# A change to a kernel

A Trainium2 kernel in raw Bass. Each change is traced through the code before it is run; then its result is given, and at the end why.

## The inputs

From the reference program:

~~~python
D_MODEL = 2048
BATCH = 1
SEQ = 512
DEPTH = 1
NORM_EPS = 1e-6
SSD_D_INNER = D_MODEL
SSD_HEAD_DIM = 64
SSD_N_HEADS = SSD_D_INNER // SSD_HEAD_DIM
SSD_D_STATE = 128
SSD_N_GROUPS = 8
SSD_CONV_WIDTH = 4
SSD_CONV_DIM = SSD_D_INNER + 2 * SSD_N_GROUPS * SSD_D_STATE
SSD_CHUNK = 128
HG_D = D_MODEL
HG_N_HEADS = 16
HG_K_DIM = HG_D // HG_N_HEADS
HG_V_DIM = HG_D // HG_N_HEADS
HG_KEY_TOTAL = HG_N_HEADS * HG_K_DIM
HG_VAL_TOTAL = HG_N_HEADS * HG_V_DIM
HG_CHUNK = 64
PEER_HEADS = 8
PEER_N_KEYS = 128
PEER_N_EXPERTS = PEER_N_KEYS * PEER_N_KEYS
PEER_TOPK = 16
PEER_D_QUERY = 256
PEER_D_HALF = PEER_D_QUERY // 2
PEER_TOKEN_BLOCK = 128
IN_SIZES = (SSD_D_INNER, SSD_CONV_DIM, SSD_N_HEADS, HG_KEY_TOTAL, HG_KEY_TOTAL, HG_VAL_TOTAL, HG_D, D_MODEL, D_MODEL)
IN_DIM = SSD_D_INNER + SSD_CONV_DIM + SSD_N_HEADS + 2 * HG_KEY_TOTAL + HG_VAL_TOTAL + HG_D + 2 * D_MODEL
kernel_name = 'hybrid_ssd_hgrn2_peer_block'
_drawn_inputs = setup_inputs
def setup_inputs(seed: int = 0) -> dict:
    key = jax.random.key(seed)
    ks = jax.random.split(key, 24)
    f32 = jnp.float32
    nrm = lambda k, shp, sc: jax.random.normal(k, shp, f32) * sc
    dt0 = jnp.exp(jax.random.uniform(ks[5], (DEPTH, SSD_N_HEADS), f32, np.log(1e-3), np.log(1e-1)))
    return {
        'x': jax.random.normal(ks[0], (BATCH, SEQ, D_MODEL), f32),
        'norm_mix_w': 1.0 + nrm(ks[1], (DEPTH, D_MODEL), 0.02),
        'w_in': nrm(ks[2], (DEPTH, D_MODEL, IN_DIM), D_MODEL ** -0.5),
        'ssd_conv_w': nrm(ks[3], (DEPTH, SSD_CONV_WIDTH, SSD_CONV_DIM), SSD_CONV_WIDTH ** -0.5),
        'ssd_conv_b': nrm(ks[4], (DEPTH, SSD_CONV_DIM), 0.02),
        'ssd_dt_bias': dt0 + jnp.log(-jnp.expm1(-dt0)),
        'ssd_a_log': jnp.log(jax.random.uniform(ks[6], (DEPTH, SSD_N_HEADS), f32, 1.0, 16.0)),
        'ssd_d': 1.0 + nrm(ks[7], (DEPTH, SSD_N_HEADS), 0.1),
        'ssd_norm_w': 1.0 + nrm(ks[8], (DEPTH, SSD_D_INNER), 0.02),
        'hg_lb': nrm(ks[9], (DEPTH + 1, HG_KEY_TOTAL), 0.1),
        'hg_norm_w': 1.0 + nrm(ks[10], (DEPTH, HG_V_DIM), 0.02),
        'w_ssd_br': nrm(ks[11], (DEPTH, SSD_D_INNER, D_MODEL), SSD_D_INNER ** -0.5),
        'w_hg_br': nrm(ks[12], (DEPTH, HG_D, D_MODEL), HG_D ** -0.5),
        'w_out': nrm(ks[13], (DEPTH, D_MODEL, D_MODEL), D_MODEL ** -0.5),
        'norm_ffn_w': 1.0 + nrm(ks[14], (DEPTH, D_MODEL), 0.02),
        'peer_w_q': nrm(ks[15], (DEPTH, D_MODEL, PEER_HEADS * PEER_D_QUERY), D_MODEL ** -0.5),
        'peer_sub_keys': nrm(ks[16], (DEPTH, PEER_HEADS, 2, PEER_N_KEYS, PEER_D_HALF), PEER_D_HALF ** -0.5),
        'peer_u': nrm(ks[17], (DEPTH, PEER_N_EXPERTS, D_MODEL), D_MODEL ** -0.5),
        'peer_v': nrm(ks[18], (DEPTH, PEER_N_EXPERTS, D_MODEL), PEER_HEADS ** -0.5),
        'final_norm_w': 1.0 + nrm(ks[19], (D_MODEL,), 0.02),
    }
def setup_inputs(seed=0):
    import zlib
    import numpy as np
    out = dict(_drawn_inputs(seed))
    spreads = {}
    factors = {'ssd_norm_w': 31.002,
     'hg_lb': 5.271,
     'hg_norm_w': 44.831,
     'final_norm_w': 24.684,
     'norm_ffn_w': 16.513}
    for name, (base, spread) in spreads.items():
        noise = np.random.default_rng([zlib.crc32(name.encode()), seed]).standard_normal(out[name].shape)
        drawn = base * np.exp(spread * noise) if base else spread * noise
        out[name] = __import__('jax').numpy.asarray(drawn.astype(out[name].dtype))
    for name, factor in factors.items():
        out[name] = (out[name] * factor).astype(out[name].dtype)
    return out
~~~

## The kernel

This version passes the check below. Parts that the changes do not touch are left out, as marked.

~~~python
from contextlib import ExitStack, contextmanager
import numpy as np
import concourse.bass as bass
from concourse import mybir
F32 = mybir.dt.float32
F32R = mybir.dt.float32r
U32 = mybir.dt.uint32
ALU = mybir.AluOpType
ACT = mybir.ActivationFunctionType
AX_X = mybir.AxisListType.X
EXP_LN_SET = "natural_log_exp_and_others"
EXP_TANH_SET = "exp_and_others"
P = 128
T = 512
D = 2048
KT = D // P
CH = 128
# ... lines 18 to 21 left out
HPG = SSD_HEADS // SSD_GROUPS
# ... lines 23 to 30 left out
PEER_HEADS = 8
KEYS = 128
TOPK = 16
GT = 32
HK = PEER_HEADS * TOPK
PIECE = 4
OWN = CH
# ... lines 38 to 77 left out
        def sem(name):
            made.append(held.enter_context(nc.semaphore(f"{stage}_{name}")))
            return made[-1]
# ... lines 81 to 88 left out
class Weights:
    def __init__(self, nc, ctx):
        self.sent_gelu = ctx.enter_context(nc.sbuf_tensor("sent_gelu", [P, 2, REST], F32, side="right"))[:]
        with nc.sbuf_tensor("gate_table", [P, 2 * KEYS * GT], F32, side="right") as table:
            self.table = table
        sb = lambda n, s, dt=F32: ctx.enter_context(nc.sbuf_tensor(f"weights_{n}", s, dt, side="right"))[:]
        self.gelu, self.w = sb("gelu", [P, VGROUP, REST]), sb("w", [P, VGROUP, REST])
        self.gate = sb("gate", [P, MADE // GT, VGROUP, GT])
        self.gate_added = sb("gate_added", [P, VGROUP, ADDED])
        self.high0, self.low0 = sb("high0", [P, VGROUP, REST], F32R), sb("low0", [P, VGROUP, REST], F32R)
    def load(self, sp, scratch, g, landed):
        sp.dma_start(self.gelu, scratch["gelu"][ds(VGROUP * g, VGROUP)].rearrange("a p t -> p a t")
                     ).then_inc(landed, 16)
        sp.dma_start(self.gate, scratch["gates"][:, :, ds(VGROUP * g, VGROUP)].rearrange("b i j t -> i b j t")
                     ).then_inc(landed, 16)
        sp.dma_start(self.gate_added, scratch["gates_added"][:, ds(VGROUP * g, VGROUP)]).then_inc(landed, 16)
    def weigh(self, vec):
        by_block = lambda x: x[:, :, 0:MADE].rearrange("p j (b t) -> p j b t", t=GT)
        vec.tensor_tensor(by_block(self.w), by_block(self.gelu), self.gate.rearrange("p b j t -> p j b t"), ALU.mult)
        return vec.tensor_tensor(self.w[:, :, MADE:REST], self.gelu[:, :, MADE:REST], self.gate_added, ALU.mult)
class Sent:
    def __init__(self, nc, ctx, until_mixed):
        sem = lambda n: ctx.enter_context(nc.semaphore(f"sent_{n}"))
        self.box = until_mixed.enter_context(nc.sbuf_tensor("sent_box", [P, 4, T], F32))
        self.y_ssd, self.y_hg, self.mix_s = sem("y_ssd"), sem("y_hg"), sem("mix_s")
# ... lines 114 to 120 stand in the diff
    def __init__(self, nc, ctx, box, into):
        sem = lambda n: ctx.enter_context(nc.semaphore(f"mixed_{n}"))
        self.raw = ctx.enter_context(nc.sbuf_tensor("mixed_raw", [P, 2, PIECE, T], F32))
        self.pairs = self.raw[:].rearrange("p a (b k) t -> p (a b) k t", k=2)
        self.last, (self.high, self.low) = box[:, 2], into
        self.landed = [sem(f"landed{i}") for i in range(4)]
        self.y_landed = {stage: [sem(f"{stage}_y{i}") for i in range(2)] for stage in ("mix_s", "mix_h")}
        self.high_ready, self.low_ready = sem("high_ready"), sem("low_ready")
# ... lines 129 to 131 left out
    def load(self, sp, src, i):
        tiles = slice(2 * i, min(2 * i + 2, KT - 1))
        sp.dma_start(self.pairs[:, i % 4, 0:tiles.stop - tiles.start],
                     src[tiles].rearrange("k p t -> p k t")).then_inc(self.landed[i % 4], 16)
    def split_high(self, nc, act, i):
        count = min(2, KT - 1 - 2 * i)
        act.wait_ge(self.landed[i % 4], 16 * (i // 4) + 16)
        nc.scalar.activation(self.high[:, 2 * i:2 * i + count], self.pairs[:, i % 4, 0:count],
                             ACT.Copy).then_inc(self.high_ready, 1)
    def split_low(self, nc, dve, i):
        count = min(2, KT - 1 - 2 * i)
        tiles = slice(2 * i, 2 * i + count)
        dve.wait_ge(self.high_ready, i + 1)
        nc.vector.tensor_tensor(self.low[:, tiles], self.pairs[:, i % 4, 0:count], self.high[:, tiles].bitcast(F32),
                                ALU.subtract).then_inc(self.low_ready, 1)
class Border:
# ... lines 148 to 150 left out
    def enter(self, engine, ring):
        if self.stage > 0:
            engine.wait_ge(self.left, self.ENGINES * self.stage)
            engine.wait_ge(ring.used, ring.base + 2)
# ... lines 155 to 158 left out
class Ring:
    def __init__(self, nc, ctx):
        sb = lambda n, dt: ctx.enter_context(nc.sbuf_tensor(f"ring_{n}", [P, 2, D], dt))
        sem = lambda n: ctx.enter_context(nc.semaphore(f"ring_{n}"))
        self.handover, self.border = Handover(), Border(nc, ctx)
        self.raw, self.high, self.low = sb("raw", F32), sb("high", F32R), sb("low", F32R)
        self.landed = [sem("landed0"), sem("landed1")]
        self.high_ready, self.low_ready, self.used = sem("high_ready"), sem("low_ready"), sem("used")
        self.base = 0
def load_tile(sp, ring, slot, tile, n):
    sp.wait_ge(ring.low_ready, ring.base + n - 1)
# ... lines 170 to 179 left out
def split_high(nc, act, ring, slot, n, pair):
    act.wait_ge(ring.landed[slot], 16 * pair + (8 * ring.base + 16))
    act.wait_ge(ring.used, ring.base + n + 1)
    nc.scalar.activation(ring.high[:, slot], ring.raw[:, slot], ACT.Copy).then_inc(ring.high_ready, 1)
# ... lines 184 to 191 left out
def product(nc, out, high, low, x_high, x_low, steps=range(KT), tokens=slice(0, T),
            wait_piece=None, wait_low=None):
    def low_step(k):
        return nc.tensor.matmul(out, low[:, k * P:(k + 1) * P], x_high[:, k, tokens], start=False, stop=(k == KT - 1),
                                skip_group_check=True)
    for k in steps:
        if wait_piece is not None and k % PIECE == 0:
            wait_piece(k // PIECE + 1)
        m = slice(k * P, (k + 1) * P)
        nc.tensor.matmul(out, high[:, m], x_high[:, k, tokens], start=(k == 0), stop=False, skip_group_check=True)
        nc.tensor.matmul(out, high[:, m], x_low[:, k, tokens], start=False, stop=False, skip_group_check=True)
        if wait_low is None:
            last = low_step(k)
    if wait_low is not None:
        wait_low()
        for k in steps:
            last = low_step(k)
    return last
def low_of(pe, ring, n):
    return lambda: pe.wait_ge(ring.low_ready, ring.base + n + 1)
def normed_pieces(vec, dve, x, w, rstd, h, scaled, high_done, low_done, steps, turned=None):
# ... lines 213 to 221 left out
def start_stage(nc, dram, ring, x, shared, eps, rstd):
    with ExitStack() as ctx:
        sem = ctx.enter_context(ring.handover.semaphores(nc, "start"))
        squares = ctx.enter_context(nc.sbuf_tensor("start_squares", [P, KT, T], F32))
        mean = ctx.enter_context(nc.psum_tensor("start_mean", [P, T], F32))
        landed = [sem(f"landed{q}") for q in range(4)]
        ones_landed, rest_landed, eps_ready = sem("ones_landed"), sem("rest_landed"), sem("eps_ready")
        squared, paired, summed, logged = sem("squared"), sem("paired"), sem("summed"), sem("logged")
        QUARTER = KT // 4
# ... lines 231 to 268 left out
                    last = nc.tensor.matmul(mean[:], shared["ones"][:], squares[:, q * QUARTER + k],
                                            start=(q == 0 and k == 0), stop=(q == 3 and k == QUARTER // 2 - 1))
            last.then_inc(summed, 1)
        @block.vector
        def _(dve):
            nc.vector.memset(eps, EPS).then_inc(eps_ready, 1)
            for q in range(4):
                first = slice(q * QUARTER, q * QUARTER + QUARTER // 2)
# ... lines 277 to 287 left out
def ssd_stage(nc, dram, ring, sent, h, const, streams, norm_mix_w, in_rstd, sums_dram, y_out, gates_out, following):
    G = SSD_GROUPS
    with ExitStack() as ctx:
        sb = lambda n, s, dt=F32: ctx.enter_context(nc.sbuf_tensor(f"sb_ssd_{n}", s, dt))
        ps = lambda n, s: ctx.enter_context(nc.psum_tensor(f"ssd_{n}", s, F32))
        sem = ctx.enter_context(ring.handover.semaphores(nc, "ssd"))
# ... lines 294 to 306 left out
        mixed = sb("mixed", [P, HPG, CH])
# ... lines 308 to 313 left out
        rstd = in_rstd
# ... lines 315 to 327 left out
        norm_w = sb("norm_w", [P, KT])
        acc = [ps(f"acc{i}", [P, T]) for i in range(2)]
# ... lines 330 to 338 left out
        acc_read = sem("acc_read")
# ... lines 340 to 356 left out
        summed = sem("summed")
# ... lines 358 to 440 left out
        def _(act):
# ... lines 442 to 456 left out
            def rooted_squares(f):
                act.wait_ge(summed, f + 1)
                chain.after(nc.scalar.activation(rstd[:], ps_squares[:], ACT.Ln, bias=const["eps"],
                                                 scale=1.0 / (2 * P)))
                nc.scalar.activation(rstd[:], rstd[:], ACT.Exp, scale=-0.5).then_inc(rooted, 1)
            def body(u, proj, comp, fin, first=False):
                p, f = u - 1, u - 2
                for s in range(SSD_TILES):
# ... lines 465 to 482 left out
                    if early(u, s):
# ... lines 484 to 489 left out
                        nc.scalar.activation(half_tanh[:, i % 2], acc[s % 2][:], ACT.Tanh,
                                             scale=0.5).then_inc(gate_read, 1)
# ... lines 492 to 511 left out
        def _(pe):
            def dt_step(k):
                o = ps_y[0][0:2 * SSD_HEADS]
                nc.tensor.matmul(o, wdt_parts[:, k], h[0][:, k], start=(k == 0), stop=False, skip_group_check=True)
                return nc.tensor.matmul(o, wdt_parts[:, k], h[1][:, k], start=False, stop=(k == KT - 1),
                                        skip_group_check=True)
# ... lines 518 to 559 left out
            def part_b(p, c):
# ... lines 561 to 565 left out
                for head in range(HPG):
# ... lines 567 to 570 left out
                    if c > 0:
                        last = nc.tensor.matmul(o, state[:, head], c_dec[:, head], start=False, stop=True,
                                                skip_group_check=True)
# ... lines 574 to 592 left out
                            last = nc.tensor.matmul(ps_squares[:], const["ones"], y_sq[:, t],
                                                    start=(t == 0), stop=(t == 1))
# ... lines 595 to 821 left out
def hg_stage(nc, dram, ring, sent, h, const, y_out, gates_out, added, following, mixed, y_ssd):
# ... lines 823 to 825 left out
    with ExitStack() as ctx:
        sb = lambda n, s, dt=F32: ctx.enter_context(nc.sbuf_tensor(f"sb_hg_{n}", s, dt))
        ps = lambda n, s: ctx.enter_context(nc.psum_tensor(f"hg_{n}", s, F32))
        sem = ctx.enter_context(ring.handover.semaphores(nc, "hg"))
# ... lines 830 to 833 left out
        norm_w = sb("norm_w", [P, 1])
# ... lines 835 to 856 left out
        ones = sb("ones", [P, P], F32R)
        ones_rounded, sq_rounded, sq_split = sem("ones_rounded"), sem("sq_rounded"), sem("sq_split")
        rstd = sb("rstd", [P, T])
        o_norm, last_tanh = sent.box[:, 2], sent.box[:, 3]
        acc = [ps(f"acc{i}", [P, T]) for i in range(2)]
# ... lines 862 to 875 left out
        acc_read = sem("acc_read")
# ... lines 877 to 888 left out
        squared, summed, rooted = sem("squared"), sem("summed"), sem("rooted")
# ... lines 890 to 955 left out
        def _(act):
# ... lines 957 to 962 left out
            def body(u, proj, comp, fin):
                p, e = u - 1, u - 2
                def next_high(s):
                    n = HG_TILES * u + s
                    split_high(nc, act, ring, (s + 1) % 2, n + 1, 2 * u + (s + 1) // 2)
# ... lines 968 to 1124 left out
        def _(dve):
# ... lines 1126 to 1166 left out
                    ins = vec.tensor_tensor_scan(b[:, tok], const["ones"][:, 0:CH], b[:, tok], 0.0,
                                                 ALU.mult, ALU.add)
# ... lines 1169 to 1208 left out
            def later(x, w, j):
# ... lines 1210 to 1329 left out
def branches_stage(nc, dram, ring, sent, h, y_ssd, y_hg, gates_s, mix_s, mix, pieces):
    with ExitStack() as ctx:
        sb = lambda n, s, dt=F32: ctx.enter_context(nc.sbuf_tensor(f"sb_mix_{n}", s, dt))
        sem = ctx.enter_context(ring.handover.semaphores(nc, "mix"))
        acc = [ctx.enter_context(nc.psum_tensor(f"mix_acc{i}", [P, T], F32)) for i in range(2)]
# ... lines 1335 to 1342 left out
def mix_branch(nc, block, sem, buffers, acc_free, name, w, ring, sent, h, y_src, prior, dst, following, pieces, gates=None,
               split=None, y_next=None):
    y_raw = pieces.raw
    y_high, y_low, before, half_tanh, acc = buffers
    sem_of = lambda n: sem(f"{name}_{n}")
    box = 0 if prior is None else 2
    mixed, gate = sent.box[:, box], sent.box[:, box + 1]
# ... lines 1350 to 1519 left out
    def _(dve):
# ... lines 1521 to 1524 left out
        def low(n):
            dve.wait_ge(ring.high_ready, ring.base + n + 1)
            nc.vector.tensor_tensor(ring.low[:, n % 2], ring.raw[:, n % 2], ring.high[:, n % 2].bitcast(F32),
                                    ALU.subtract).then_inc(ring.low_ready, 1)
        dve.wait_ge(ring.low_ready, ring.base + 1)
        low(1)
        for i in range(KT // PIECE):
# ... lines 1532 to 1535 left out
            nc.vector.tensor_tensor(y_low[:, piece], y_raw[:, i % 2], y_high[:, piece].bitcast(F32),
                                    ALU.subtract).then_inc(y_low_ready, 1)
        low(3)
        def late_body(n):
# ... lines 1540 to 1543 left out
            dve.wait_ge(ring.used, ring.base + n + late + 3)
            dve.wait_ge(stored, 16 * n)
            nc.vector.tensor_tensor(mixed, acc[n % 2][:], gate, ALU.mult).then_inc(mixed_ready, 1)
        def body(n, slot=0, product_at=None, first=False, last=False):
# ... lines 1548 to 1555 left out
            dve.wait_ge(ring.used, ring.base + (2 * n + 4 if product_at is None else product_at + 3))
            if not first:
                dve.wait_ge(stored, 16 * n)
            product_done = nc.vector.tensor_tensor(mixed, acc[1 if product_at is None else slot][:], gate, ALU.mult)
            if prior is None:
                product_done.then_inc(mixed_ready, 1)
            else:
                chain.after(product_done)
                dve.wait_ge(before_landed, 16 * n + 16)
                nc.vector.tensor_tensor(mixed, mixed, before[:], ALU.add).then_inc(mixed_ready, 1)
        for n in range(PAIRS):
            body(n, slot=n, product_at=PAIRS + n, first=n == 0)
        per = 0 if prior is None else 1
        with dve.Fori(PAIRS, late - 1) as n:
# ... lines 1570 to 1572 left out
        body(late - 1, last=split is not None)
        for n in range(late, KT):
            late_body(n)
        if split is not None:
# ... lines 1577 to 1583 stand in the diff
        m_high, m_low = mixed.high, mixed.low
        acc = [ctx.enter_context(nc.psum_tensor(f"out_acc{i}", [P, T], F32)) for i in range(2)]
        x_landed, added = sem("x_landed"), sem("added")
        square = sb("square", [P, 2, T])
# ... lines 1588 to 1593 stand in the diff
        def _(sp):
            ring.border.enter(sp, ring)
            sp.dma_start(x_mid[:], dram["x_t"]).then_inc(x_landed, 16)
            with sp.Fori(1, KT // 2) as i:
# ... lines 1598 to 1600 left out
            load_ahead(sp, ring, KT, following)
# ... lines 1602 to 1608 left out
        def _(act):
            ring.border.enter(act, ring)
            nc.scalar.preload_act_table_set(EXP_LN_SET)
            for i in range(mixed.AHEAD + 2, mixed.TILES):
                mixed.split_high(nc, act, i)
            nc.scalar.activation(m_high[:, KT - 1], mixed.last, ACT.Copy).then_inc(mixed.high_ready, 1)
            split_high(nc, act, ring, 1, 1, 0)
            def square_of(n, slot):
                act.wait_ge(added, n + 3)
                act.wait_ge(summed, n + 1)
                nc.scalar.activation(square[:, slot], x_mid[:, ds(n, 1)].rearrange("p a t -> p (a t)"),
                                     ACT.Square).then_inc(squared, 1)
            split_high(nc, act, ring, 0, 2, 1)
            square_of(0, 0)
            with act.Fori(1, KT // 2) as i:
# ... lines 1624 to 1630 stand in the diff
            nc.scalar.activation(rstd, rstd, ACT.Exp, scale=-0.5)
            ring.border.leave(act)
        @block.tensor
        def _(pe):
            def project(n, slot):
                pe.wait_ge(ring.high_ready, ring.base + n + 1)
                pe.wait_ge(added, n + 1)
                product(nc, acc[slot][:], ring.high[:, slot], ring.low[:, slot], m_high, m_low,
                        wait_low=low_of(pe, ring, n)).then_inc(ring.used, 1)
            pe.wait_ge(ring.low_ready, ring.base + 1)
            for i in range(mixed.TILES + 1):
                pe.wait_ge(mixed.low_ready, i + 1)
                last = product(nc, acc[0][:], ring.high[:, 0], ring.low[:, 0], m_high, m_low,
# ... lines 1644 to 1654 stand in the diff
            nc.vector.nop().then_inc(added, 2)
            nc.vector.nop().then_inc(summed, 2)
            for i in range(mixed.AHEAD, mixed.TILES):
                mixed.split_low(nc, dve, i)
            dve.wait_ge(mixed.high_ready, mixed.TILES + 1)
            nc.vector.tensor_tensor(m_low[:, KT - 1], mixed.last, m_high[:, KT - 1].bitcast(F32),
                                    ALU.subtract).then_inc(mixed.low_ready, 1)
            dve.wait_ge(x_landed, 16)
            def add(n, s):
                dve.wait_ge(ring.used, ring.base + n + 3)
                x = x_mid[:, ds(n, 1)].rearrange("p a t -> p (a t)")
                nc.vector.tensor_tensor(x, x, acc[s][:], ALU.add).then_inc(added, 1)
            def add_square(n, s):
                dve.wait_ge(squared, n + 1)
                dve.wait_ge(summed, n + 2)
                nc.vector.tensor_tensor(total[:], total[:], square[:, s], ALU.add).then_inc(summed, 1)
            add(0, 0)
# ... lines 1672 to 1682 stand in the diff
def gather(pool, rows, table, row_of, k, slot):
    return pool.indirect_dma_start(rows[0:OWN, slot], None, table,
                                   bass.IndirectOffsetOnAxis(ap=row_of[0:OWN, k:k + 1], axis=0))
def route_stage(nc, dram, ring, sent, h, x, norm_w, rstd, const, scratch, row_of, weight, weights, following):
    with ExitStack() as ctx:
        sb = lambda n, s, dt=F32: ctx.enter_context(nc.sbuf_tensor(f"sb_rt_{n}", s, dt))
        ps = lambda n, s: ctx.enter_context(nc.psum_tensor(f"rt_{n}", s, F32))
        sem = ctx.enter_context(ring.handover.semaphores(nc, "rt"))
        HEADS = PEER_HEADS
        FIRST = 4 * HEADS
        BEFORE = 2 * HEADS
# ... lines 1694 to 1703 left out
        table = weights.table[:].rearrange("p (b j t) -> p b j t", b=2, j=KEYS)
# ... lines 1705 to 1731 left out
        query = carve(2, T)
# ... lines 1733 to 1738 left out
        half_at = carve(NC, TOPK).bitcast(U32)
        half_pos = carve(NC, TOPK)
        hit = pair
        best = carve(NC, PEER_HEADS, TOPK)
        total = carve(NC, PEER_HEADS)
        chosen = carve(2, NC, PEER_HEADS, TOPK)
        added_place = carve(LOTS, HK)
        acc = [ps(f"acc{i}", [P, T]) for i in range(2)]
        ps_score = [ps(f"score{i}", [P, NC, KEYS]) for i in range(2)]
        ps_gate = [ps(f"gate{i}", [P, T]) for i in range(BANKS)]
        acc_read = sem("acc_read")
        score_done = sem("score_done")
        score_read = sem("score_read")
        gelu_stored = sent.gelu
# ... lines 1753 to 1767 left out
        added = [sem(f"added{i}") for i in range(PEER_HEADS)]
# ... lines 1769 to 1776 left out
        def _(sp):
# ... lines 1778 to 1784 left out
                load_tile(sp, ring, s, one(dram["w_query"][ds(2 * head + s, 1)]), n)
            def load_keys(n, key, slot):
                load_tile(sp, ring, slot, one(dram["u_tiles"][ds(key, 1)]), n)
            def store(n, key, s):
                sp.wait_ge(acc_read, n + 3)
                sp.dma_start(one(scratch["gelu"][ds(key, 1)]), gelu[:, s]).then_inc(gelu_stored[s], 16)
# ... lines 1791 to 1836 left out
            sp.dma_start(in_rows(x), scratch["x_tok"]).then_inc(sent.x_tok, 16)
# ... lines 1838 to 1852 left out
        def _(pool):
            ring.border.enter(pool, ring)
            def fetch(k):
                pool.wait_ge(dotted, k + 1)
                gather(pool, rows, dram["u_rows"], row_of, k, k % SLOTS).then_inc(gathered[k % SLOTS], 16)
            def add_gates(e):
                head = e // TOPK
                if e % TOPK == 0 and head > 0:
                    pool.wait_ge(added[head - 1], 16 * LOTS * TOPK)
                for lot in range(LOTS):
                    pool.indirect_dma_start(scratch["gates_added"].rearrange("i j (t a) -> (i j t) a", a=1),
                                            bass.IndirectOffsetOnAxis(ap=added_at[:, lot, e:e + 1], axis=0),
                                            added_gate[:, lot, e:e + 1], None,
                                            compute_op=ALU.add).then_inc(added[head], 16)
# ... lines 1867 to 1871 left out
                    pool.wait_ge(added_ready, 1)
                add_gates(k)
            ring.border.leave(pool)
        @block.scalar
# ... lines 1876 to 1883 stand in the diff
                    act.wait_ge(tok_stored[k % TOK], 16 * (k // TOK))
                nc.scalar.activation(tok[k % TOK], ps_gate[k % TOK][:], ACT.Copy).then_inc(x_kept, 1)
            def next_high(n, pair, s):
                split_high(nc, act, ring, 1 - s, n + 1, pair + s)
            def activate(n, s, turns):
# ... lines 1889 to 1903 stand in the diff
                    activate(2 * i + (FIRST + s), s, i + HEADS)
            for i in range(FREE_PAIRS):
                if i == EXP_AFTER:
                    act.wait_ge(exp_in, 1)
# ... lines 1908 to 1911 left out
            def ones_of(i, b):
# ... lines 1913 to 1921 left out
                nc.scalar.activation(hot2[:, b % 2], far[:], ACT.Relu, bias=const["ones"][:, 0:1],
                                     scale=-1.0).then_inc(ones_at, 1)
            def gate_block(blk, buf):
                act.wait_ge(table_stored, 16 * blk + 16)
                with act.Fori(0, BLOCK_TURNS) as j:
                    i = blk * BLOCK_TURNS + j
                    for s in range(2):
# ... lines 1929 to 1932 left out
                        for b in range(s * BANKS // 2, (s + 1) * BANKS // 2):
                            act.wait_ge(made, BANKS * i + (b + 1 + BANKS))
                            nc.scalar.activation(
                                table[:, buf, :, ds((j * BANKS + b) * GROUP, GROUP)].rearrange("p j t -> p t j"),
                                ps_gate[b][:].rearrange("p (t j) -> p t j", t=GROUP), ACT.Copy).then_inc(taken, 1)
# ... lines 1938 to 1940 left out
            with act.Fori(FREE_PAIRS + GATE_PAIRS, PAIRS - 1) as i:
                pair(i)
            act.wait_ge(v_weighted, 1)
            nc.scalar.activation(weights.high0, weights.w, ACT.Copy).then_inc(v_split, 1)
            pair(PAIRS - 1)
            split_high(nc, act, ring, 1, KT + KEYS + 1, (KT + KEYS) // 2)
# ... lines 1947 to 1950 left out
        def _(pe):
            nc.tensor.nop().then_inc(score_done, 2)
            def turn_x(k):
                if k >= TOK:
                    pe.wait_ge(x_kept, k - TOK + 1)
                for c in range(NC):
                    last = nc.tensor.transpose(ps_gate[k % TOK][:, c * P:(c + 1) * P], x[:, k, c * P:(c + 1) * P],
                                               const["ident"])
                last.then_inc(x_turned, 1)
# ... lines 1960 to 1972 stand in the diff
                pe.wait_ge(x_kept, KT)
                for k in range(KT):
                    o = ps_gate[k // 4][0:OWN, k % 4 * P:(k % 4 + 1) * P]
                    nc.tensor.matmul(o, h[0][:, k, 0:OWN], ident[:], start=True, stop=False)
                    last = nc.tensor.matmul(o, h[1][:, k, 0:OWN], ident[:], start=False, stop=True)
                last.then_inc(h_turned, 1)
            def project(n, s, tokens=slice(OWN, T)):
                pe.wait_ge(ring.high_ready, ring.base + n + 1)
                pe.wait_ge(acc_read, n + 1)
                def low_and_read():
                    pe.wait_ge(ring.low_ready, ring.base + n + 1)
                    pe.wait_ge(acc_read, n + 2)
                product(nc, acc[s][:, 0:tokens.stop - tokens.start], ring.high[:, s], ring.low[:, s], h[0], h[1],
                        tokens=tokens, wait_low=low_and_read if s == 1 and tokens.start > 0 else low_of(pe, ring, n)
                        ).then_inc(ring.used, 1)
            def match(i, s):
                pe.wait_ge(acc_read, 4 * i + (s + 3))
                pe.wait_ge(score_read, 2 * i + (s + 1))
                for c in range(NC):
                    last = nc.tensor.matmul(ps_score[s][:, c],
                                            query[:, s, c * P:(c + 1) * P],
                                            one_of(keys, 2 * i + s),
                                            start=True, stop=True)
# ... lines 1996 to 2002 stand in the diff
            match(0, 1)
            project(3, 1)
            with pe.Fori(1, HEADS) as i:
                project(4 * i, 0, slice(0, T))
                project(4 * i + 1, 1, slice(0, T))
                match(i, 0)
                project(4 * i + 2, 0)
                match(i, 1)
                project(4 * i + 3, 1)
            for n in range(FIRST, FIRST + 2 * FREE_PAIRS):
                project(n, n % 2)
            pe.wait_ge(gates_ready, 1)
            for a, src in enumerate((chosen[:, 0], chosen[:, 1], best)):
                for c in range(NC):
                    last = nc.tensor.transpose(ps_gate[a][:, c * P:(c + 1) * P],
                                               src[:, c].rearrange("p h k -> p (h k)"), const["ident"])
            last.then_inc(turned, 1)
            with pe.Fori(0, GATE_PAIRS) as i:
# ... lines 2021 to 2030 left out
            with pe.Fori(FREE_PAIRS + GATE_PAIRS, PAIRS) as i:
                for s in range(2):
                    project(2 * i + (FIRST + s), s)
        @block.vector
        def _(dve):
# ... lines 2036 to 2038 left out
            vec.nop().then_inc(acc_read, 2)
            vec.nop().then_inc(score_read, 2)
            vec.nop().then_inc(made, BANKS)
            vec.nop().then_inc(taken, BANKS)
# ... lines 2043 to 2048 stand in the diff
            for a in range(KT // 4):
                ins = vec.tensor_copy(h_tok[0:OWN, a * 4 * P:(a + 1) * 4 * P], ps_gate[a][0:OWN])
            ins.then_inc(h_taken, 1)
# ... lines 2052 to 2063 left out
            for head in range(PEER_HEADS):
                for s in range(2):
                    dve.wait_ge(score_done, 2 * head + s + 3)
                    vec.tensor_copy(score[:, s], ps_score[s][:]).then_inc(score_read, 1)
                    dve.wait_ge(score_read, 2 * head + s + 3)
# ... lines 2069 to 2087 left out
            vec.tensor_tensor(flat, flat, of_rows, ALU.subtract).then_inc(exp_in, 1)
# ... lines 2089 to 2095 left out
            vec.tensor_copy(row_of[0:OWN], dots[0:OWN]).then_inc(own_ready, 1)
# ... lines 2097 to 2166 left out
def output_stage(nc, dram, ring, sent, x_tok, const, scratch, row_of, weight, weights, out):
    with ExitStack() as ctx:
        sb = lambda n, s, dt=F32: ctx.enter_context(nc.sbuf_tensor(f"sb_op_{n}", s, dt))
        sem = ctx.enter_context(ring.handover.semaphores(nc, "op"))
# ... lines 2171 to 2184 left out
        norm_w = sb("norm_w", [P, D])
        spare = sb("spare", [P, HALF])
        sums = sb("sums", [P, NC, 2])
        rstd = sb("rstd", [P, NC])
# ... lines 2189 to 2197 left out
        summed = sem("summed")
# ... lines 2199 to 2241 left out
        def _(act):
# ... lines 2243 to 2264 left out
            for i, c in enumerate(FINISH):
                act.wait_ge(sums_ready, i + 1)
                nc.scalar.activation(rstd[:, c:c + 1], sums[:, c, 0:1], ACT.Ln, bias=const["eps"],
                                     scale=1.0 / D).then_inc(logged, 1)
# ... lines 2269 to 2271 left out
        def _(pe):
# ... lines 2273 to 2292 left out
            def first_half():
                def two_tiles(i, s):
                    o = ps_out[i][:]
                    toks = slice(i // 2 * CH, (i // 2 + 1) * CH)
                    for j in (2 * s, 2 * s + 1):
# ... lines 2298 to 2301 left out
                        last = nc.tensor.matmul(o, high, v_low[s][:, m], start=False, stop=(j == GROUP - 1),
                                                skip_group_check=True)
# ... lines 2304 to 2319 left out
        def _(dve):
# ... lines 2321 to 2351 left out
            def group(g, buf, static):
                for half in range(2):
                    first = static and g == 0
# ... lines 2355 to 2385 left out
            def scale(c):
# ... lines 2387 to 2405 left out
            dve.wait_ge(summed, HK + 4)
# ... lines 2407 to 2421 left out
            scale(1)
            add_output(last, 1, 4, 1)
            scale(2)
# ... lines 2425 to 2427 left out
            sum_of(3)
            scale(0)
            scale(3)
def peer_front(nc, dram, ring, sent, h, const, vecs, scratch, row_of, weight, later, mixed, until_mixed):
# ... lines 2432 to 2438 stand in the diff
                following)
    return weights, in_rows(x_mid[:])
SHAPES = {
    "x_t": [P, KT, T], "norm_mix_w": [P, KT], "norm_ffn_w": [P, KT], "final_norm_w": [P, D],
    "w_ssd": [SSD_GROUPS * SSD_TILES, P, D], "w_dt": [P, KT, SSD_HEADS],
    "w_hg": [HG_HEADS * HG_TILES, P, D],
    "w_mix_s": [2 * KT, P, D], "w_mix_h": [2 * KT, P, D], "w_out": [KT, P, D], "w_query": [KT, P, D],
# ... lines 2446 to 2450 left out
    "ident": [P, P], "ones": [P, P], "upto": [P, P], "level_mask": [P, CH // 2 + 2 * AHEADS],
    "count": [P, P], "token": [P, 1],
}
def program(nc):
    dram = {n: nc.dram_tensor(n, s, F32, kind="ExternalInput").ap() for n, s in SHAPES.items()}
# ... lines 2456 to 2462 left out
    scratch = {n: nc.dram_tensor(n, s, F32).ap() for n, s in (
        ("gates", [MADE // GT, P, KEYS, GT]), ("gates_added", [KEYS, KEYS, ADDED]), ("gelu", [KEYS, P, REST]), ("x_tok", [P, NC, D]))}
    with ExitStack() as ctx:
        sb = lambda n, s, dt=F32: ctx.enter_context(nc.sbuf_tensor(n, s, dt))
        ctx.enter_context(nc.sbuf_tensor("right_edge", [P, nc.sbuf_top % LINE // 4], F32, side="right"))
        const, eps, vecs, shared = constants(nc, ctx)
        row_of, weight = sb("row_of", [P, HK], U32), sb("own_weight", [P, HK])
        dram["v_rows"] = dram["v_tiles"].rearrange("a p n -> (a p) n")
        with ExitStack() as rings:
            ring = Ring(nc, rings)
            later = ctx.enter_context(ExitStack())
            with nc.Block() as block:
                ring.block = block
                with ExitStack() as products:
                    h = [products.enter_context(nc.sbuf_tensor(f"h_{n}", [P, KT, T], F32R)) for n in ("high", "low")]
                    until_mixed = products.enter_context(ExitStack())
                    sent = Sent(nc, ctx, until_mixed)
                    with ExitStack() as tmp:
                        streams = tmp.enter_context(nc.sbuf_tensor("streams", [P, 3 * SSD_TILES, T], F32))
                        rstd = tmp.enter_context(nc.sbuf_tensor("in_rstd", [P, T], F32))
# ... lines 2483 to 2485 left out
                    mixed = Mixed(nc, until_mixed, sent.box, h)
                    hg_stage(nc, dram, ring, sent, h, const, y_hg, gates_s, scratch["gates_added"], dram["w_mix_s"], mixed, y_ssd)
                    branches_stage(nc, dram, ring, sent, h, y_ssd, y_hg, gates_s, mix_s, mix, mixed)
                    weights, x_tok = peer_front(nc, dram, ring, sent, h, const, vecs, scratch, row_of[:], weight[:], later, mixed,
                                         until_mixed)
                output_stage(nc, dram, ring, sent, x_tok, const, scratch, row_of[:], weight[:], weights, out)
def constants(nc, ctx):
# ... lines 2493 to 2496 left out
    const = {n: shared[n][:] for n in ("ident", "ones", "upto")}
# ... lines 2498 to 2504 left out
def laid_out(inp):
# ... lines 2506 to 2524 left out
    r["w_query"] = tiles_of(a["peer_w_q"][0])
# ... lines 2526 to 2542 left out
    for w in QUARTERS[1:]:
        for j in range(3):
            later = (4 * w * np.arange(CH // (4 * w))[:, None] + np.arange((j + 1) * w, 4 * w)[None]).reshape(1, -1)
# ... lines 2546 to 2557 left out
~~~

## The check

Each version is built for the chip and then run in the instruction-level simulator with its race detector on. The run must end, and the outputs must be finite and agree with the reference within bounds. A version can fail by a data race, a semaphore race, a deadlock, NaN or inf, wrong values, a read of memory that it has not written, or a refusal by the build. The simulator fills memory that was never written with NaN and refuses most reads of bytes that still belong to an earlier tile. The race detector takes semaphore waits and drains, with what follows from them, as order. Queue order serves between TensorE's matmuls and transposes, except in the row-tile case below; on another engine it does not order a compute instruction's write after an earlier compute instruction's read, whatever the distance. It also counts as data races, when nothing orders them, two engines on one PSUM bank and 32-partition quadrant, reads included; two matmuls from different row tiles of one tiling mode into one bank and quadrant; and two Pool instructions in which different Q7 cores both read or both write the same 16 partitions, the cores being counted from each operand's start partition. A wait on an engine's compute instruction covers its earlier compute instructions. Most reads of SBUF or PSUM bytes last written under another tensor's name are refused, padding included.

## Change 1, to the kernel above

~~~diff
--- before.py
+++ after.py
@@ -114,7 +114,7 @@
         self.ssd_gates = [sem("ssd_gates0"), sem("ssd_gates1")]
         self.last_gate = sem("last_gate")
         self.gelu = [sem("gelu0"), sem("gelu1")]
-        self.x_tok = sem("x_tok")
+        self.x_tok, self.query_read = sem("x_tok"), sem("query_read")
 class Mixed:
     TILES = KT // 2
     AHEAD = 4
@@ -1577,7 +1577,7 @@
             ring.border.leave(dve)
     ring.base += TILES
     return mixed_ready
-def out_stage(nc, dram, ring, mixed, x_mid, rstd, const, following):
+def out_stage(nc, dram, ring, sent, mixed, x_mid, norm_w, rstd, const, following):
     with ExitStack() as ctx:
         sb = lambda n, s, dt=F32: ctx.enter_context(nc.sbuf_tensor(f"sb_out_{n}", s, dt))
         sem = ctx.enter_context(ring.handover.semaphores(nc, "out"))
@@ -1588,6 +1588,8 @@
         total = sb("total", [P, T])
         mean = ctx.enter_context(nc.psum_tensor("out_mean", [P, T], F32))
         squared, summed, mean_done, logged = sem("squared"), sem("summed"), sem("mean_done"), sem("logged")
+        freed, weighed_high, weighed_low = sem("freed"), sem("weighed_high"), sem("weighed_low")
+        SQUARE_AT, ADD_AT, MEAN_AT = KT - 4, KT - 6, 4
         w = dram["w_out"]
         block = ring.block
         @block.sync
@@ -1624,7 +1626,16 @@
                 for s in range(2):
                     split_high(nc, act, ring, 1 - s, 2 * i + (s + 1), i + s)
                     square_of(2 * i + (s - 1), 1 - s)
-            square_of(KT - 1, 1)
+            for k in range(KT):
+                if k == SQUARE_AT:
+                    square_of(KT - 1, 1)
+                if k < KT - 1:
+                    act.wait_ge(freed, k + 1)
+                else:
+                    act.wait_ge(ring.used, ring.base + KT + 2)
+                act.wait_ge(added, k + 3)
+                nc.scalar.activation(m_high[:, k], x_mid[:, k], ACT.Copy,
+                                     scale=norm_w[:, k:k + 1]).then_inc(weighed_high, 1)
             act.wait_ge(mean_done, 1)
             nc.scalar.activation(rstd, mean[:], ACT.Ln, bias=const["eps"], scale=1.0 / D).then_inc(logged, 1)
             act.wait_ge(logged, 1)
@@ -1644,11 +1655,24 @@
                                range(2 * i, min(2 * i + 2, KT - 1)) if i < mixed.TILES else range(KT - 1, KT))
             last.then_inc(ring.used, 1)
             project(1, 1)
-            with pe.Fori(1, KT // 2) as i:
+            with pe.Fori(1, KT // 2 - 1) as i:
                 for s in range(2):
                     project(2 * i + s, s)
-            pe.wait_ge(summed, KT + 2)
-            nc.tensor.matmul(mean[:], const["ones"], total[:], start=True, stop=True).then_inc(mean_done, 1)
+            project(KT - 2, 0)
+            pe.wait_ge(ring.low_ready, ring.base + KT)
+            pe.wait_ge(added, KT)
+            for k in range(KT):
+                last = product(nc, acc[1][:], ring.high[:, 1], ring.low[:, 1], m_high, m_low, range(k, k + 1))
+                last.then_inc(freed if k < KT - 1 else ring.used, 1)
+            pe.wait_ge(ring.low_ready, ring.base + KT + 1)
+            pe.wait_ge(added, KT + 1)
+            for k in range(KT):
+                if k == MEAN_AT:
+                    pe.wait_ge(summed, KT + 2)
+                    nc.tensor.matmul(mean[:], const["ones"], total[:], start=True, stop=True).then_inc(mean_done, 1)
+                pe.wait_ge(weighed_low, k + 1)
+                last = product(nc, acc[0][:], ring.high[:, 0], ring.low[:, 0], m_high, m_low, range(k, k + 1))
+                last.then_inc(sent.query_read if k < KT - 1 else ring.used, 1)
         @block.vector
         def _(dve):
             ring.border.enter(dve, ring)
@@ -1672,11 +1696,22 @@
             add(1, 1)
             dve.wait_ge(squared, 1)
             nc.vector.tensor_copy(total[:], square[:, 0]).then_inc(summed, 1)
-            with dve.Fori(1, KT // 2) as i:
+            with dve.Fori(1, KT // 2 - 1) as i:
                 for s in range(2):
                     add(2 * i + s, s)
                     add_square(2 * i + (s - 1), 1 - s)
-            add_square(KT - 1, 1)
+            add(KT - 2, 0)
+            add_square(KT - 3, 1)
+            add_square(KT - 2, 0)
+            for k in range(KT):
+                if k == ADD_AT:
+                    add(KT - 1, 1)
+                if k == SQUARE_AT:
+                    add_square(KT - 1, 1)
+                dve.wait_ge(weighed_high, k + 1)
+                nc.vector.scalar_tensor_tensor(m_low[:, k], x_mid[:, k], norm_w[:, k:k + 1],
+                                               m_high[:, k].bitcast(F32), ALU.mult,
+                                               ALU.subtract).then_inc(weighed_low, 1)
             ring.border.leave(dve)
     ring.base += KT
     ring.border.passed()
@@ -1876,8 +1911,13 @@
         def _(act):
             ring.border.enter(act, ring)
             nc.scalar.activation(ident[:], const["ident"], ACT.Copy).then_inc(ident_ready, 1)
+            split_high(nc, act, ring, 1, 1, 0)
             for k in range(KT):
                 act.wait_ge(x_scaled, k + 1)
+                if k < KT - 1:
+                    act.wait_ge(sent.query_read, k + 1)
+                else:
+                    act.wait_ge(ring.used, ring.base + 3)
                 nc.scalar.activation(h[0][:, k], x[:, k], ACT.Copy).then_inc(x_high, 1)
                 act.wait_ge(x_turned, k + 1)
                 if k >= TOK:
@@ -1889,15 +1929,21 @@
                 act.wait_ge(ring.used, ring.base + n + 3)
                 act.wait_ge(gelu_stored[s], 16 * turns + 16)
                 nc.scalar.activation(gelu[:, s], acc[s][:, 0:REST], ACT.Gelu).then_inc(acc_read, 1)
-            with act.Fori(0, HEADS) as i:
+            def head(i, first=False):
                 for s in range(2):
-                    next_high(4 * i + s, 2 * i, s)
-                    act.wait_ge(ring.used, ring.base + 4 * i + (s + 3))
-                    act.wait_ge(score_done, 2 * i + (s + 1))
-                    nc.scalar.activation(query[:, s], acc[s][:], ACT.Copy).then_inc(acc_read, 1)
+                    if not (first and s == 0):
+                        next_high(4 * i + s, 2 * i, s)
+                        act.wait_ge(ring.used, ring.base + 4 * i + (s + 3))
+                        act.wait_ge(score_done, 2 * i + (s + 1))
+                        if first:
+                            act.wait_ge(acc_read, 3)
+                        nc.scalar.activation(query[:, s], acc[s][:], ACT.Copy).then_inc(acc_read, 1)
                 for s in range(2):
                     next_high(4 * i + (2 + s), 2 * i + 1, s)
                     activate(4 * i + (2 + s), s, i)
+            head(0, True)
+            with act.Fori(1, HEADS) as i:
+                head(i)
             def pair(i):
                 for s in range(2):
                     next_high(2 * i + (FIRST + s), i + FIRST // 2, s)
@@ -1960,13 +2006,21 @@
             def project_pieces():
                 for k in range(TURN_AHEAD):
                     turn_x(k)
-                pe.wait_ge(ring.low_ready, ring.base + 1)
-                pe.wait_ge(acc_read, 1)
+                pe.wait_ge(ring.high_ready, ring.base + 2)
+                pe.wait_ge(acc_read, 2)
                 for k in range(KT):
                     if k + TURN_AHEAD < KT:
                         turn_x(k + TURN_AHEAD)
                     pe.wait_ge(x_low, k + 1)
-                    last = product(nc, acc[0][:], ring.high[:, 0], ring.low[:, 0], h[0], h[1], range(k, k + 1))
+                    m = slice(k * P, (k + 1) * P)
+                    nc.tensor.matmul(acc[1][:], ring.high[:, 1, m], h[0][:, k], start=(k == 0), stop=False,
+                                     skip_group_check=True)
+                    nc.tensor.matmul(acc[1][:], ring.high[:, 1, m], h[1][:, k], start=False, stop=False,
+                                     skip_group_check=True)
+                pe.wait_ge(ring.low_ready, ring.base + 2)
+                for k in range(KT):
+                    last = nc.tensor.matmul(acc[1][:], ring.low[:, 1, k * P:(k + 1) * P], h[0][:, k], start=False,
+                                            stop=(k == KT - 1), skip_group_check=True)
                 last.then_inc(ring.used, 1)
             def turn_h():
                 pe.wait_ge(ident_ready, 1)
@@ -1996,7 +2050,6 @@
                 last.then_inc(score_done, 1)
             project_pieces()
             turn_h()
-            project(1, 1, slice(0, T))
             pe.wait_ge(table_stored, 32)
             match(0, 0)
             project(2, 0)
@@ -2043,6 +2096,8 @@
             vec.nop().then_inc(dotted, SLOTS)
             vec.nop().then_inc(dot_kept, SLOTS)
             normed_pieces(vec, dve, x, norm_w, rstd, h, x_scaled, x_high, x_low, range(KT + LAG), x_turned)
+            dve.wait_ge(ring.used, ring.base + 3)
+            vec.tensor_tensor(query[:, 0], acc[0][:], rstd, ALU.mult).then_inc(acc_read, 1)
             for s in range(2):
                 dve.wait_ge(gelu_stored[s], 16)
             dve.wait_ge(h_turned, 1)
@@ -2432,7 +2487,7 @@
     following = [half_pair(dram["v_tiles"], slice(2 * s, 2 * s + 2), 0) for s in range(2)]
     x_mid = later.enter_context(nc.sbuf_tensor("x_mid_front", [P, KT, T], F32, side="right"))
     rstd = later.enter_context(nc.sbuf_tensor("ffn_rstd", [P, T], F32, side="right"))
-    out_stage(nc, dram, ring, mixed, x_mid, rstd[:], const, dram["w_query"])
+    out_stage(nc, dram, ring, sent, mixed, x_mid, vecs["norm_ffn_w"], rstd[:], const, dram["w_query"])
     until_mixed.close()
     weights = Weights(nc, later)
     route_stage(nc, dram, ring, sent, h, x_mid[:], vecs["norm_ffn_w"], rstd[:], const, scratch, row_of, weight, weights,
~~~

### Trace

1. The diff, hunk by hunk.
   - `Sent` gains the semaphore `query_read`.
   - `out_stage` takes `sent` and `norm_w`, and adds `freed`, `weighed_high`, `weighed_low` and the constants SQUARE_AT 12, ADD_AT 10, MEAN_AT 4.
   - ACT overwrites `m_high[:, k]` with `x_mid * norm_w`, rounded.
   - PE runs tile 15 piecewise into `acc[1]`, then tile 16 (the first query tile) into `acc[0]` from ring slot 0, with the mean matmul inside tile 16's loop, at k = 4.
   - DVE shortens its loop, moves `add(15)` and `add_square(15)` into the k loop, and writes `m_low[:, k]`.
   - Route ACT does `split_high` of tile 1 at the start, waits for `query_read` before writing `h[0]`, and peels head 0.
   - Route PE: `project_pieces` now does tile 1 into `acc[1]`, with the low steps last; `project(1, 1, ...)` goes.
   - Route DVE adds `vec.tensor_tensor(query[:, 0], acc[0][:], rstd, ALU.mult)`.
   - `peer_front` passes the new arguments.

2. `used` arithmetic in out. `enter` waits `ring.base + 2`, and tile n ending gives base+n+3. Static tile 0 gives base+3 and `project(1, 1)` base+4. The Fori now covers i = 1..6, tiles 2..13, and `project(14, 0)` gives base+17. Tile 15's piece k = 15 gives base+18, which is the KT + 2 that ACT waits for. Tile 16's last piece gives base+19, which is route base+3. Route `enter` asks for route base+2, so it is met.

3. Is `acc` free for the new products? `added` starts at 2 and `add(n)` brings it to n+3. Tile 15 into `acc[1]` waits 16, which is `add(13)`, the last DVE Fori trip (i = 6, s = 1). Tile 16 into `acc[0]` waits 17, which is `add(14)`. Both bank reuses are ordered.

4. Can the out stage deadlock around the mean? PE reaches k = 4 of tile 16 and waits `summed` 18, which is `add_square(15)`. DVE does that at k = 12, after `weighed_low` 12. That needs `weighed_high` 12, hence `freed` 12, which comes from tile 15 and is already complete. `square_of(15)` on ACT, before its own k = 12, waits `added` 18. That comes from `add(15)` at DVE k = 10, which needs only `used` base+18 and ten highs. It also waits `summed` 16, which is `add_square(13)`, before the DVE loop. `add_square(14)` needs `squared` 15, given in ACT's last Fori trip (i = 7, s = 1). No cycle.

5. Is `m_high[:, k]` overwritten while tile 15 reads it? `product(..., range(k, k + 1))` runs all three matmuls of k and increments `freed` on the last. ACT waits `freed >= k + 1`, or base+18 for k = 15. The TensorE page says matmuls complete in program order, so the increment covers all three. DVE writes `m_low[:, k]` only after `weighed_high`, so it follows too. The source `x_mid[:, k]` is final at `added` k+3: 3 for k = 0, 10 for k = 7, 18 for k = 15. DVE emits `add(15)` at k = 10, so the last wait can be met.

6. Operands. The new `scalar_tensor_tensor` forms x·w minus high from SBUF, with a [P, 1] scalar, into the F32R low tensor. ACT Copy with a [P, 1] scale is an ordinary affine. Leaving rstd out of the weighing is compensated by the DVE multiply in route, because rstd varies with the token on the free axis.

7. Tile 16's ring halves. ACT's Fori runs to i = 7, s = 1: `split_high` of n = 16 in slot 0, awaiting base+17. Who makes its low part, given that PE waits base+17 on `low_ready` inside out? The old route PE waited the same value at its start. The producing lines are left out, so a low made only after the route border would stop PE here. The mix stage's opening wait for its tile 0 before its own `low(1)` suggests that the low of a next tile is made ahead. Nothing printed turns this into a hang.

8. Reuse of `h` in route. ACT writes `h[0][:, k]` after `query_read >= k + 1`, or `used` base+3 for k = 15. Those increments sit on tile 16's matmuls, fifteen of them plus the `used` one. That order closes.

9. Counts in route. `acc_read` begins at 2. `project_pieces` waits 2; the DVE read makes 3; ACT's first query copy waits `used` base+4, which tile 1 gives, and `acc_read` 3, then makes 4. `match(0, 0)` waits 3 and `project(2, 0)` waits 3. The highs stay in order: tile 1, then tile 2 from `next_high(1, 0, 1)`, then 3 and 4. The counts agree with the old ones and each increment is ordered behind the previous.

10. Who writes the bytes that the new DVE line reads? `query[:, 0]` comes from route's `acc[0]`, which is `acc = [ps(f"acc{i}", [P, T]) for i in range(2)]` with `ps` naming it `rt_acc0`. The product was written in `out_stage` to `nc.psum_tensor(f"out_acc{i}", [P, T], F32)`, that is `out_acc0`. The tensor is not returned or passed: `peer_front` hands over `sent`, `mixed`, `x_mid`, norm_w and rstd, none of which holds `acc`.

11. Could some route instruction write `rt_acc0` before that read? Route PE's work ahead of it is `turn_x` into `ps_gate`, tile 1 into `acc[1]`, and `turn_h` into `ps_gate`. The next write to `acc[0]` is `project(2, 0)`, which waits `acc_read` 3, the increment of this very read. So under the name `rt_acc0` nothing is ever written before DVE reads it. If both tensors share a bank, the values are the right ones, but they were last written as `out_acc0`. If they do not share, the bytes belong to something else. The check refuses most reads of bytes last written under another tensor's name.

12. Does the border or the `used` wait help? `dve.wait_ge(ring.used, ring.base + 3)` orders the access in time, so it is no race. It does not change the owner of the bytes. The PSUM page says data persists physically; that makes the scheme sound on silicon, and the check is stricter.

13. Weighing. The out stage's reordering closes in every count, with the unseen low of tile 16 the one open point before route. The read of `rt_acc0` is certain on every schedule, and it precedes any output. The forecast is a refused read of bytes that another tensor wrote.

Verdict before the run: it reads memory that it has not written, or goes out of bounds (chance of passing: 9 in 100).

### Result

The version read memory that it had not written, or went out of bounds.

~~~text
RuntimeError: Attempt to read data for psum tensor rt_acc0 (id: 23) accessed memory that's potentially conflicting with
  - out_acc0 (line 1585, 
~~~

## Trying a fix

Steps 10 and 11 found this fault: the message's `rt_acc0` is the operand of the new `query[:, 0]` multiply, and `out_acc0` is where tile 16 was written. The message is cut after line 1585. A repair must keep one pair of tensors through both stages, released before `output_stage`.

~~~diff
--- before.py
+++ after.py
@@ -1578,10 +1578,9 @@
     ring.base += TILES
     return mixed_ready
-def out_stage(nc, dram, ring, sent, mixed, x_mid, norm_w, rstd, const, following):
+def out_stage(nc, dram, ring, sent, mixed, x_mid, norm_w, rstd, const, following, acc):
     with ExitStack() as ctx:
         sb = lambda n, s, dt=F32: ctx.enter_context(nc.sbuf_tensor(f"sb_out_{n}", s, dt))
         sem = ctx.enter_context(ring.handover.semaphores(nc, "out"))
         m_high, m_low = mixed.high, mixed.low
-        acc = [ctx.enter_context(nc.psum_tensor(f"out_acc{i}", [P, T], F32)) for i in range(2)]
         x_landed, added = sem("x_landed"), sem("added")
         square = sb("square", [P, 2, T])
@@ -1719,5 +1718,5 @@
     return pool.indirect_dma_start(rows[0:OWN, slot], None, table,
                                    bass.IndirectOffsetOnAxis(ap=row_of[0:OWN, k:k + 1], axis=0))
-def route_stage(nc, dram, ring, sent, h, x, norm_w, rstd, const, scratch, row_of, weight, weights, following):
+def route_stage(nc, dram, ring, sent, h, x, norm_w, rstd, const, scratch, row_of, weight, weights, following, acc):
     with ExitStack() as ctx:
         sb = lambda n, s, dt=F32: ctx.enter_context(nc.sbuf_tensor(f"sb_rt_{n}", s, dt))
@@ -1779,5 +1778,4 @@
         chosen = carve(2, NC, PEER_HEADS, TOPK)
         added_place = carve(LOTS, HK)
-        acc = [ps(f"acc{i}", [P, T]) for i in range(2)]
         ps_score = [ps(f"score{i}", [P, NC, KEYS]) for i in range(2)]
         ps_gate = [ps(f"gate{i}", [P, T]) for i in range(BANKS)]
@@ -2488,9 +2486,12 @@
     x_mid = later.enter_context(nc.sbuf_tensor("x_mid_front", [P, KT, T], F32, side="right"))
     rstd = later.enter_context(nc.sbuf_tensor("ffn_rstd", [P, T], F32, side="right"))
-    out_stage(nc, dram, ring, sent, mixed, x_mid, vecs["norm_ffn_w"], rstd[:], const, dram["w_query"])
+    products = ExitStack()
+    acc = [products.enter_context(nc.psum_tensor(f"ffn_acc{i}", [P, T], F32)) for i in range(2)]
+    out_stage(nc, dram, ring, sent, mixed, x_mid, vecs["norm_ffn_w"], rstd[:], const, dram["w_query"], acc)
     until_mixed.close()
     weights = Weights(nc, later)
     route_stage(nc, dram, ring, sent, h, x_mid[:], vecs["norm_ffn_w"], rstd[:], const, scratch, row_of, weight, weights,
-                following)
+                following, acc)
+    products.close()
     return weights, in_rows(x_mid[:])
 SHAPES = {
~~~

Tile 16 is written and read as `ffn_acc0`, so the name no longer changes between matmul and multiply. Route still holds two accumulators, two score banks and, likely, four gate banks: eight in all, and `products.close()` frees the pair before `output_stage`. The counts stay as traced. The remaining risk is a second fault behind the first one, such as an overlap of `query` with another carved buffer or an order that rests on left-out lines. Chance of passing: 80 in 100.

The patched version passed the check.

The run confirms that one pair, `ffn_acc0` and `ffn_acc1`, kept open through both stages, removes the refusal, and that it fits PSUM; it was not run on a chip. With the patch the allocation keeps the bank, and nothing else is allocated over it in between. The instructions and waits are the same as in the failing version; if `rt_acc0` had the address of `out_acc0`, as the overlap and the allocation order suggest, a chip runs the same program and only the check is quieted. What the patch adds is that the shared bank no longer depends on where two separate allocations land. Only `acc[0]` carries a value across the stages, so the pair need not be shared as the try says: one shared tensor for `acc[0]` would be enough. It adds no wait and gives up no part of the change. No other place needs mending. The value of `BANKS` stands in a left-out line, but `ps_gate[k // 4]` with `KT` at 16 reaches index 3, so there are at least four gate banks; beside two accumulators and two score banks, the eight banks of PSUM leave room for no more.

## Why change 1 failed

The deciding rule comes from the stated check: most reads of bytes last written under another tensor's name are refused, and DVE's multiply here is such a read. A semaphore orders the read in time but does not change the name under which the bytes were written.

Before the change, route's own `project_pieces` wrote route's `acc[0]`, so the first query product was made and read under one name.

The PSUM page of the Trainium skill says that nothing resets data within a process, and `used` orders the read. A chip would likely get the right values from the failing version; that is not run.

The trace in hindsight. The forecast was right, and by the real cause: steps 10 and 11 hold, and step 12 rightly separated order from ownership. The counts recheck: `used` base+18 after tile 15 and base+19 after tile 16, `added` 16 and 17, `summed` 18, `acc_read` 3.

Step 11 left open whether the two tensors share a bank; the message shows that they overlap. Step 7 rested on left-out lines for tile 16's low part. The patched version keeps that wait and passed, so that doubt closes there, as it does for the reordered waits of steps 3 to 5, 8 and 9.

To carry over. When a change moves a PSUM product into an earlier stage and leaves its read in a later one, check that both use the same tensor object: a semaphore that carries the order across, or an equal bank, does not satisfy a check that goes by tensor name.
